# A change to a kernel

A Trainium2 kernel in raw Bass. Each change is traced through the code before it is run; then its result is given, and at the end why.

## The inputs

From the reference program:

~~~python
D_MODEL = 1024
BATCH = 1
SEQ = 256
DEPTH = 2
N_MIXERS = 2
HEAD_DIM = 64
N_HEADS = D_MODEL // HEAD_DIM
ATTN_WIDTH = N_HEADS * HEAD_DIM
ROPE_THETA = 10000.0
NORM_EPS = 1e-6
NSA_KV_HEADS = 2
NSA_GROUP = N_HEADS // NSA_KV_HEADS
NSA_KV_WIDTH = NSA_KV_HEADS * HEAD_DIM
NSA_BRANCHES = 3
CMP_LEN = 32
CMP_STRIDE = 16
CMP_HIDDEN = 256
SLC_LEN = 64
SLC_TOP = 16
WIN_LEN = 512
NSA_IN = ATTN_WIDTH + 6 * NSA_KV_WIDTH + ATTN_WIDTH + NSA_BRANCHES * N_HEADS
SLC_Q_BLOCK = 32
WIN_Q_BLOCK = 128
DIL_PATTERNS = ((128, 1), (512, 4), (2048, 16))
DIL_GROUP_HEADS = (N_HEADS - 2 * (N_HEADS // 3), N_HEADS // 3, N_HEADS // 3)
DIL_IN = 4 * ATTN_WIDTH
DIL_Q_BLOCK = 32
DEPTH_2 = 1
CONV_A_WIDTH = 512
CONV_A_K = 3
DN_HEADS = 8
DN_DK = 128
DN_DV = 128
DN_CONV_K = 5
CHUNK = 64
DN_QK = DN_HEADS * DN_DK
DN_VW = DN_HEADS * DN_DV
N_BRANCH = 2
D_FF = 2816
N_MOD = 9
EPS = 1e-6
IN_COLS = sum(SPLIT_SIZES)
SPLIT_OFFSETS = tuple(int(v) for v in np.cumsum(SPLIT_SIZES)[:-1])
def setup_inputs(seed=0):
    out = dict(first_inputs(seed))
    for name, value in second_inputs(seed + 1).items():
        if name != "x":
            out[name + "_2"] = value
    return out
def setup_inputs(seed=0):
    import zlib
    import numpy as np
    out = dict(_drawn_inputs(seed))
    spreads = {}
    factors = {'norm_g': 3.882,
     'ada_b': 3.415,
     'nsa_pe_k': 8.0,
     'nsa_pe_v': 7.076,
     'nsa_ck_w1': 3.04,
     'nsa_ck_w2': 2.987,
     'norm_ffn1_2': 5.51,
     'norm_mix_2': 2.919,
     'a_log_fwd_2': 2.958,
     'dn_norm_2': 63.535,
     'norm_ffn2_2': 21.918,
     'norm_final_2': 8.697}
    for name, (base, spread) in spreads.items():
        noise = np.random.default_rng([zlib.crc32(name.encode()), seed]).standard_normal(out[name].shape)
        drawn = base * np.exp(spread * noise) if base else spread * noise
        out[name] = jnp.asarray(drawn.astype(out[name].dtype))
    for name, factor in factors.items():
        out[name] = (out[name] * factor).astype(out[name].dtype)
    return out
~~~

## The kernel

This version passes the check below. Parts that the changes do not touch are left out, as marked.

~~~python
from contextlib import ExitStack
import numpy as np
import concourse.bass as bass
from concourse import mybir
P = 128
T = 256
TT = T // P
D = 1024
KC = D // P
NH, DH = 16, 64
G, HG = 2, 8
SCALE = DH ** -0.5
# ... lines 13 to 17 left out
DN_HEADS, DN_D = 8, 128
# ... lines 19 to 25 left out
ACT = mybir.ActivationFunctionType
AX = mybir.AxisListType.X
CHUNKS = 2
UNIT = 512 * CHUNKS
RING = 6
# ... lines 31 to 36 stand in the diff
BESIDE = (("nsa", 4), ("nsa", 5), ("dil", 6), ("dil", 7))
HP = 4
BEHIND = 20
DIL_MASK = ((0, 6, "window"), (6, 11, 4), (11, 16, 16))
N_LEVELS = 6
HALF = P // 2
def constants():
    p = np.arange(P)
    parts, where, at = [], {}, 0
    def add(name, a):
        nonlocal at
        a = np.asarray(a, np.float32).reshape(P, -1)
        parts.append(a)
# ... lines 50 to 87 left out
ADA_ON_PE = (3,)
class Plan:
    def __init__(self, stages):
        self.units = []
        self.count = {"split": 0, "pe": 0, "ada": 0}
        self.outputs = {}
        self.freers = []
        self.pair, self.prev, last = [], [], {}
# ... lines 96 to 98 left out
        for kind, key, lots, freers in stages:
            first = len(self.units)
            consumer = {"ada": "ada", "pe": "pe", "gemm": "split", "ada_mix": None, "beside": None}[kind]
            for i, dmas in enumerate(lots):
                if kind == "ada_mix":
                    consumer = "pe" if key[i] in ADA_ON_PE else "ada"
                elif kind == "beside":
                    consumer = "ada" if key[i][0] == "ada" else "split"
                slot = len(self.units) % RING
                self.slot_total[slot] += 16 * len(dmas)
                self.arrive.append(self.slot_total[slot])
                self.units.append((dmas, consumer, self.count[consumer]))
                self.count[consumer] += 1
            units = list(range(first, len(self.units)))
            if kind == "ada":
                for u in units:
                    self.ada_at[u] = key[1]
            if kind == "ada_mix":
                for n in range(4):
                    self.outputs["ada", n] = (None, [u for u, m in zip(units, key) if m == n])
                self.ada_at.update((u, n) for u, n in zip(units, key) if n not in ADA_ON_PE)
            elif kind == "beside":
                for name in dict.fromkeys(key):
                    mine = [u for u, m in zip(units, key) if m == name]
                    self.outputs[name] = (None if name[0] == "ada" else len(self.freers), mine)
                    if name[0] == "ada":
                        self.ada_at.update((u, name[1]) for u in mine)
                    else:
                        self.add_output(name, freers, last)
            elif kind == "gemm":
                self.outputs[key] = (len(self.freers), units)
                self.add_output(key, freers, last)
# ... lines 131 to 146 left out
    def add_output(self, key, freers, last):
        pair = 3 if key in BESIDE else (1 + sum(p < 2 for p in self.pair)) % 2
        self.freers.append(freers)
        self.pair.append(pair)
        self.prev.append(last.get(pair))
        last[pair] = len(self.freers) - 1
    def free_count(self, eng, tt, o):
        return sum(eng in f[tt] for f in self.freers[:o + 1])
def column_units(w, width_cols, kc_total, kc=CHUNKS):
    lots = []
    for k0 in range(0, kc_total, kc):
        kn = min(kc, kc_total - k0)
        dmas, at = [], 0
        for ap, c0, cn in w:
            dmas.append((ap[k0 * P:(k0 + kn) * P, c0:c0 + cn].rearrange("(k p) n -> p k n", p=P), kn, width_cols, at, cn))
            at += cn
        lots.append(dmas)
# ... lines 164 to 168 left out
Z_AT = 3 * CONV_A + QKV
BA_AT = Z_AT + DN_HEADS * DN_D
GATE_W = 416
def first_stages(A):
# ... lines 173 to 175 left out
    ada0, ada1 = A["ada_w"][0], A["ada_w"][1]
    w, o, ck, cv = A["nsa_w_in"][0], A["nsa_w_out"][0], A["nsa_ck_w1"][0], A["nsa_cv_w1"][0]
    dw, do = A["dil_w_in"][0], A["dil_w_out"][0]
    a2 = A["w_ada_2"][0]
    def ada(n):
        src = (ada0, ada1, a2)[min(n // 6, 2)]
        c = 512 * (n - 6 * min(n // 6, 2))
        return ("ada", ("ada", n), column_units([(src, c, 512)], 512, KC), None)
    def gemm(stage, j, ap, c, n, freers, kc=KC):
        return ("gemm", (stage, j), column_units([(ap, c, n)], n, kc), freers)
    order = (0, 0, 3, 0, 0, 1, 3, 1, 1, 1, 3, 2, 2, 3, 2, 2)
    lots = {n: iter(ada(n)[2]) for n in range(4)}
    s = [("ada_mix", order, [next(lots[n]) for n in order], None)]
    kw_gates = ("gemm", ("nsa", 3), column_units([(w, 1536, 256), (w, 2816, 48)], 304, KC), both)
    def beside(outputs, adas, lead):
        big = [(key, dmas) for key, ap, c in outputs for dmas in column_units([(ap, c, 512)], 512, KC)]
        small = [(("ada", n), dmas) for n in adas for dmas in ada(n)[2]]
        order = []
        for i, unit in enumerate(big):
            order += [unit] + small[lead * i:lead * (i + 1)]
        return ("beside", [key for key, _ in order], [dmas for _, dmas in order], act)
    s += [gemm("nsa", 2, w, 1024, 512, both), ada(4), kw_gates, ada(5)]
    s += [gemm("nsa", 0, w, 0, 512, both), ada(6), gemm("nsa", 1, w, 512, 512, both), ada(7)]
    s += [("pe", ("cmp", 0), column_units([(ck, 0, 256)], 256, 16, 2 * CHUNKS), None),
          ("pe", ("cmp", 1), column_units([(cv, 0, 256)], 256, 16, 2 * CHUNKS), None)]
    s.append(beside([(("nsa", 4 + j), w, 1792 + 512 * j) for j in range(2)], range(8, 12), 2))
# ... lines 202 to 210 stand in the diff
    dve, act = {0: ("dve",), 1: ("dve",)}, {0: ("act",), 1: ("act",)}
    gated = {0: ("gated",), 1: ("gated",)}
    s = []
    def ffn(name, up, down, adas):
        for j in range(FFN_OUTS):
            s.append(("gemm", (name + "_up", j),
                      column_units([(up, 256 * j, 256), (up, D_FF + 256 * j, 256)], 512, KC), dve))
            if j in adas:
# ... lines 219 to 225 stand in the diff
    both = {0: ("dve", "act"), 1: ("dve", "act")}
    s.append(gemm("ba", 0, w, BA_AT, GATE_W, both))
    for j in range(3):
        s.append(gemm("ca", j, w, CONV_A * j, CONV_A, (act, act, dve)[j]))
# ... lines 230 to 243 stand in the diff
    t += turns("qkv", 12, "act") + turns("prod", 2) + turns("cab", 2, "dve") + turns("v", 4) + turns("grow", 1, "act")
    t += turns("y_b", 4, "dve") + turns("merged", 4, "dve")
    return t + turns("norm4", 4, "dve") + turns("ffn2_h", FFN_OUTS, "dve")
def turns(name, n, reader=None):
    return [(name, b, reader or ("act", "dve")[b % 2]) for b in range(n)]
def left_order(last_block):
    names = [("norm0", 4), ("nsa_o", 4), ("norm1", 4), ("dil_o", 4)]
    if last_block == 2:
        names += [("norm2", 4), ("ffn1_h", FFN_OUTS), ("norm3", 4), ("y_a", 2), ("y_b", 4), ("merged", 4),
# ... lines 253 to 265 left out
def build(nc, A, const_ap, out, last_block=2):
    ctx = ExitStack()
    with ctx:
# ... lines 269 to 285 left out
        ada_acc = sb("ada_acc", [P, SUMS, 512])
# ... lines 287 to 304 left out
        bank = [ctx.enter_context(nc.psum_tensor(f"bank{i}", [P, 512], F32))[:, :] for i in range(8)]
# ... lines 306 to 340 left out
        ada_summed = sem("ada_summed")
        mod_ready = sem("mod_ready")
# ... lines 343 to 357 left out
        stages, ada_stage, gemm_stage = first_stages(A)
        if last_block == 2:
            stages += second_stages(A, ada_stage, gemm_stage)
        plan = Plan(stages)
# ... lines 362 to 368 left out
        def turn_count(name, b):
            i = TURN_AT[name, b]
            return sum(e == TURNS[i][2] for n, _, e in TURNS[:i + 1] if n == "norm0" or (n, 0) not in LEFT_AT)
# ... lines 372 to 377 left out
        def stream_to(who, last):
            eng = ENG[who]
            if stream_end[who] is not None:
                last = min(last, stream_end[who])
            while streamed[who] <= last:
                u = streamed[who]
                streamed[who] += 1
                dmas, consumer, v = plan.units[u]
                if consumer == "split":
                    n = dmas[0][1] * dmas[0][2]
                    raw, hi, lo = ring[:, u % RING, 0:n], w_hi[:, v % SPLIT, 0:n], w_lo[:, v % SPLIT, 0:n]
                    if who == "act":
                        await_unit(eng, u)
                        if v >= SPLIT:
                            eng.wait_ge(hi_used, v - SPLIT + 1)
                            e, ordinal = plan.rest_of[plan.split_units[v - SPLIT]]
                            eng.wait_ge(lo_ready[e], ordinal + 1)
                        eng.copy(hi, raw).then_inc(hi_ready, 1)
                    elif who == plan.rest_of[u][0]:
                        eng.wait_ge(hi_ready, v + 1)
                        if v >= SPLIT:
                            eng.wait_ge(parts_used, v - SPLIT + 1)
                        eng.tensor_tensor(lo, raw, hi.bitcast(F32), ALU.subtract).then_inc(lo_ready[who], 1)
                elif consumer == "ada" and who == "dve":
# ... lines 402 to 408 stand in the diff
            v = plan.units[plan.outputs[stage, j][1][-1]][2] + int(more * (KC // 2 // CHUNKS))
            stream_to(who, plan.split_units[min(v, len(plan.split_units) - 1)])
        lefts_used = set()
        def gemm(pe, stage, j, left, ready, n, kc_total=KC):
            for _ in gemm_steps(pe, stage, j, left, ready, n, kc_total):
                pass
# ... lines 415 to 509 left out
        def await_turns_read(eng, name, banks):
# ... lines 511 to 513 left out
            for e in ("dve", "act"):
                last = [b for b in banks if turn_reader(name, b) == e]
                if last:
                    eng.wait_ge(turn_read[e], turn_count(name, last[-1]))
        def ada_step(n, kk):
            dve, link = nc.vector, chain["dve"]
            u = plan.outputs["ada", n][1][kk // CHUNKS]
            acc = ada_acc[:, n % SUMS, :]
            if n >= SUMS and kk == 0 and n - SUMS not in ADA_ON_PE:
                dve.wait_ge(ada_summed, n - SUMS + 1 - sum(a < n - SUMS for a in ADA_ON_PE))
# ... lines 524 to 541 left out
        def ada_beside(n0, i):
            n, kk = n0 + i // 8, i % 8
            ada_step(n, kk)
            if kk % CHUNKS == CHUNKS - 1:
                u = plan.outputs["ada", n][1][kk // CHUNKS]
# ... lines 547 to 559 stand in the diff
                                   start=True, stop=True)
            else:
                for c in range(4):
                    r = 4 * n + c
                    mm = pe.matmul(bank[6][:, c * P:(c + 1) * P], ones, acc[:, c * P:(c + 1) * P],
                                   start=True, stop=False)
                    mm = pe.matmul(bank[6][:, c * P:(c + 1) * P], bias_pick(r), rows[0:120, 2, :],
                                   start=False, stop=True)
            mm.then_inc(ada_summed, 1)
        def ada_direct(pe, n, first, last):
            acc = bank[n][:, 0:16]
            for i, u in enumerate(plan.outputs["ada", n][1]):
                if not first <= i < last:
# ... lines 573 to 584 left out
        def ada_collect_up_to(n):
            while collected[0] < n:
                ada_collect(collected[0])
        def ada_collect(n):
            dve, link = nc.vector, chain["dve"]
# ... lines 590 to 609 stand in the diff
            else:
                row = gate_row[:, layer % 2, 512 * (part % 2):512 * (part % 2) + 512]
                half_ffn = 0.5 if layer in (2, 4) else 1.0
                dve.tensor_scalar(row, bank[6][:, :], half_ffn, None, ALU.mult).then_inc(mod_ready, 1)
        def norm0_pool(pool):
# ... lines 615 to 635 left out
        def norm0_left_dve(dve):
            dve.wait_ge(mod_ready, 4)
# ... lines 638 to 654 left out
        RESIDUALS = ("nsa_out", "dil_out", "ffn1_down", "mix_out", "ffn2_down")
        A_HALF, B_HALF = slice(0, 512), slice(512, D)
        def stat_at(layer, field, tt, gained=False):
            return stat[:, 6 if gained else layer + 1, field, tt:tt + 1]
        def residual_half_dve(dve, layer):
            stage = RESIDUALS[layer]
            for tt in range(TT):
# ... lines 662 to 664 left out
                dve.wait_ge(mod_ready, 6 * layer + 5)
# ... lines 666 to 680 left out
        def residual_tile_dve(dve, layer, tt):
# ... lines 682 to 684 left out
            dve.wait_ge(mod_ready, 6 * layer + 6)
# ... lines 686 to 696 left out
        def square(act, layer, tt, half, gained=False):
# ... lines 698 to 746 left out
        def norm_turn(pe, layer, tt, h):
            name, b = f"norm{layer + 1}", 2 * tt + h
# ... lines 749 to 757 left out
        def shift_left_act(act, layer, tt, h):
            name, b = f"norm{layer + 1}", 2 * tt + h
            act.wait_ge(mod_ready, 6 * layer + 10)
# ... lines 761 to 768 left out
        def split_left_dve(dve, layer, tt, h):
            name, b = f"norm{layer + 1}", 2 * tt + h
# ... lines 771 to 776 left out
        def norm_dve(dve, layer, link):
            last, first = plan.outputs[RESIDUALS[layer], 1][1], plan.outputs[NORMED[layer]][1]
            stream_to("dve", last[-1])
# ... lines 780 to 785 left out
            stream_to("dve", first[1])
            split_left_dve(dve, layer, 1, 0)
            stream_to("dve", first[2])
            split_left_dve(dve, layer, 1, 1)
            stream_to("dve", first[3])
        def norm_act(act, layer):
            last, first = plan.outputs[RESIDUALS[layer], 1][1], plan.outputs[NORMED[layer]][1]
            stream_to("act", last[3])
            square_half_act(act, layer)
            stream_to("act", last[-1])
            square_tile_act(act, layer, 0)
            stream_to("act", first[0])
            shift_left_act(act, layer, 0, 0)
            stream_to("act", first[1])
            shift_left_act(act, layer, 0, 1)
            square_tile_act(act, layer, 1)
            stream_to("act", first[3])
# ... lines 803 to 809 left out
        def into_norm(pe, layer, left, ready, kc_total=KC):
            last = gemm_steps(pe, RESIDUALS[layer], 1, left, ready, 512, kc_total, by_tile=4)
            first = gemm_steps(pe, *NORMED[layer], from_lhs, f"norm{layer + 1}", 512, by_tile=4, hi_first=True)
            tile = 3 * KC
            for _ in range(6 * (kc_total - KC) + tile + TURN_BEHIND[0]):
                next(last)
            norm_turn(pe, layer, 0, 0)
            for _ in last:
# ... lines 818 to 876 left out
        class Attention:
# ... lines 878 to 940 left out
            def dve(self, dve, link, weigh, beside, last_masked, first_half):
                n = len(self.items)
                for p in range(self.steps + 2):
                    if p < self.steps:
                        for i in (2 * p, 2 * p + 1):
                            self.mask(dve, i)
                        dve.wait_ge(self.masked_done, 2 * p + 2)
                        dve.tensor_scalar(self.bias[:, 2 * p:2 * p + 2, :], self.top[:, 2 * p:2 * p + 2, :], -SCALE, None,
                                          ALU.mult).then_inc(self.bias_ready, 1)
                        beside(2 * p)
                        if p == self.steps - 1:
                            last_masked()
                    if 0 <= 2 * p - 1 < n:
                        self.copy_turned(dve, 2 * p - 1)
                    if p == self.steps:
                        first_half()
                    if p < self.steps:
                        beside(2 * p + 1)
                    if p >= 3 and p % 2 == 1:
                        weigh((p - 3) // 2)
# ... lines 961 to 974 left out
            def act(self, act, beside):
                for p in range(self.steps + 1):
# ... lines 977 to 981 left out
                    if p < self.steps:
                        self.exps(act, 2 * p + 1)
                        beside(p)
# ... lines 985 to 1020 left out
        ROPES = [("nsa", 2), ("nsa", 3), ("nsa", 0), ("nsa", 1), ("dil", 0), ("dil", 1), ("dil", 2), ("dil", 3)]
# ... lines 1022 to 1052 left out
        def nsa_dve(dve, link):
# ... lines 1054 to 1086 left out
            stream_end["dve"] = plan.outputs["ada", 7][1][-1]
            rope_parts(dve, ("nsa", 1), lambda tt: gemm_bank("nsa", 1, tt)[:, :], 8)
            stream_end["dve"] = None
            ada_collect_up_to(8)
# ... lines 1091 to 1143 left out
            def weigh(grp):
# ... lines 1145 to 1160 left out
            def first_half():
                dve.wait_ge(o_added, 4)
                gated(0)
            nsa_att.dve(dve, link, weigh, lambda i: ada_beside(8, i), lambda: None, first_half)
            last = nsa_att.groups - 1
            o = nsa_o[:, :, NH - HP:NH, :]
            dve.wait_ge(nsa_att.pv_read, last + 1)
            link(dve.tensor_tensor(o, o, o_part[:, last % 2, :, :, :], ALU.add))
            turned_left_dve(dve, "nsa_o", range(2))
            stream_to("dve", out_units[0])
            dve.wait_ge(o_added, last)
            gated(1)
            stream_to("dve", out_units[2])
            turned_left_dve(dve, "nsa_o", range(2, 4))
            stream_ahead("dve", "nsa_out", 0)
            ada_collect_up_to(12)
        def await_rotation(act, j, tt):
            act.wait_ge(bank_free["dve", tt], plan.free_count("dve", tt, plan.outputs["nsa", j][0]))
        def nsa_act(act):
# ... lines 1180 to 1197 left out
            for j in range(2):
                stream_end["act"] = plan.outputs["ada", 7][1][-1]
# ... lines 1200 to 1210 left out
            stream_to("act", plan.outputs["nsa", 4][1][1])
# ... lines 1212 to 1223 left out
        BESIDE_UNITS = {stage: [u for s, j in BESIDE if s == stage for u in plan.outputs[s, j][1]] for stage in ("nsa", "dil")}
        def beside_act(act, stage, unit, take, z):
            units = BESIDE_UNITS[stage]
            if take:
                take_beside(act, stage, {"nsa": 4, "dil": 6}[stage], z)
            stream_to("act", units[min(unit, len(units) - 1)])
# ... lines 1230 to 1234 left out
        def await_z(dve, stage, half):
# ... lines 1236 to 1238 left out
            for tt in range(TT):
                last = [key for key in BESIDE if key[0] == stage][-1]
                dve.wait_ge(bank_free["act", tt], plan.free_count("act", tt, plan.outputs[last][0]))
# ... lines 1242 to 1251 left out
        def rounded_halves_act(act, name, units, stage, z):
            stream_to("act", units[1])
            turned_left_act(act, name, range(2))
            silu_z_rest(act, stage, z)
            stream_to("act", units[2])
            turned_left_act(act, name, range(2, 4))
            stream_to("act", units[3])
        def nsa_pool(pool):
# ... lines 1260 to 1262 left out
            stream_end["pool"] = plan.outputs["ada", 7][1][-1]
# ... lines 1264 to 1266 left out
            for grp in range(nsa_att.groups - 1):
                stream_to("pool", units[min(grp + 2, len(units) - 1)])
# ... lines 1269 to 1276 left out
            stream_to("pool", units[-1])
# ... lines 1278 to 1293 left out
        def nsa_pe(pe):
            def project(j, n=512):
                gemm(pe, "nsa", j, from_lhs, "norm0", n)
            project(2)
            ada_sum(pe, 4)
            project(3, 304)
            ada_sum(pe, 5)
# ... lines 1301 to 1311 left out
            ada_sum(pe, 6)
            project(1)
            ada_sum(pe, 7)
            for kv in range(2):
                pe.wait_ge(blocks_ready, kv + 1)
                if kv == 0:
                    pe.wait_ge(mod_ready, 8)
# ... lines 1319 to 1349 left out
            pe.wait_ge(mod_ready, 8)
# ... lines 1351 to 1377 left out
            for n in range(8, 12):
                ada_sum(pe, n)
            into_norm(pe, 0, from_lhs, "nsa_o")
        dil = Space(nsa_rope_end)
        dil_q, dil_k, dil_v = [dil.take(TT, NH, DH) for _ in range(3)]
        dil_z = dil.take(TT, D)
        dil_qT, dil_kT = dil.take(KC, T), dil.take(KC, T)
        dil_o = dil.take(TT, NH, DH)
        lse, lse_e = dil.take(TT, NH), dil.take(TT, NH)
        lse_top, lse_sum, alpha_den = [dil.take(TT) for _ in range(3)]
        alpha = dil.take(TT, 3)
# ... lines 1389 to 1391 left out
        def dil_item(h):
            return (lambda tt: dil_qT[head_rows(h), h // 2, tt * P:(tt + 1) * P],
                    lambda: dil_kT[head_rows(h), h // 2, :], dil_mask(h), lambda kt: dil_v[:, kt, h, :])
        dil_att = Attention("dil_att", Space(0), dil.take(4, 3 * P), [dil_item(h) for h in range(NH)])
        lse_shifted, lse_exp = sem("lse_shifted"), sem("lse_exp")
# ... lines 1397 to 1409 stand in the diff
                weight = dil_att.rden[:, grp, :, :].rearrange("p t (h o) -> p t h o", o=1)
                dve.tensor_tensor(dil_o[:, :, HP * grp:HP * (grp + 1), :], dil_att.results(grp),
                                  weight.broadcast_to([P, TT, HP, DH]), ALU.mult).then_inc(dil_att.pv_read, 1)
            def shift_tops():
                tops = dil_att.top.rearrange("p h t -> p t h")
# ... lines 1415 to 1417 left out
            def group_weights():
                dve.wait_ge(dil_att.exp_done, NH)
                dve.wait_ge(lse_exp, 1)
                link(dve.tensor_tensor(lse_e, lse_e, dil_att.den.rearrange("p h t -> p t h"), ALU.mult))
# ... lines 1422 to 1432 left out
            def gated(half):
                await_z(dve, "dil", half)
# ... lines 1435 to 1439 left out
                            ins = dve.scalar_tensor_tensor(o, o, alpha[:, tt, i:i + 1], dil_z[:, tt, a * DH:b * DH],
                                                           ALU.mult, ALU.mult)
                ins.then_inc(o_ready, 1)
            out_units = plan.outputs["dil_out", 0][1]
            def first_half():
# ... lines 1445 to 1451 stand in the diff
            gated(1)
# ... lines 1453 to 1458 stand in the diff
                    await_output(act, "dil", j, tt)
                    act.copy(dil_v[:, tt, 8 * (j - 4):8 * (j - 4) + 8, :], gemm_bank("dil", j, tt).rearrange(
                        "p (h d) -> p h d", d=DH)).then_inc(bank_free["act", tt], 1)
                if j == 4:
# ... lines 1463 to 1465 left out
            dil_att.act(act, lambda p: beside_act(act, "dil", p + 2, p == 4, dil_z))
            act.wait_ge(lse_shifted, 1)
            act.activation(lse_e, lse, ACT.Exp, scale=SCALE).then_inc(lse_exp, 1)
            silu_z(act, "dil", dil_z)
            rounded_halves_act(act, "dil_o", plan.outputs["dil_out", 0][1], "dil", dil_z)
        def dil_pool(pool):
            for j, d in enumerate((dil_q, dil_q, dil_k, dil_k)):
                rope_add(pool, ("dil", j), lambda tt: [d[:, tt, 8 * (j % 2):8 * (j % 2) + 8, :]], 8)
            stream_ahead("pool", "dil", 7, 0)
            residual_half_pool(pool, 1)
            rstd_pool(pool, 1)
        def dil_pe(pe):
# ... lines 1478 to 1484 stand in the diff
                if j == 5:
# ... lines 1486 to 1498 stand in the diff
        first_gain, last_gain = dil_z[:, 0, :], gate_row[:, 1, :]
        GAINS = {1: (first_gain, 1, gained), 4: (last_gain, 2, result)}
        silu_done, h_ready = sem("silu_done"), sem("h_ready")
        ffn = Space(0)
        up_a, up_h = ffn.take(2, TT, 256), ffn.take(2, TT, 256)
        assert ffn.at <= UP_AT and UP_AT + 2 * FC * T <= ARENA
# ... lines 1505 to 1515 stand in the diff
                            await_turn(dve, name + "_h", j - 2)
# ... lines 1517 to 1528 stand in the diff
                if j < FFN_OUTS:
                    for tt in range(TT):
                        await_output(act, name + "_up", j, tt)
                        act.activation(up_a[:, j % 2, tt, :], gemm_bank(name + "_up", j, tt)[:, 0:256],
# ... lines 1533 to 1544 stand in the diff
                        pe.wait_ge(bank_free["dve", tt], plan.free_count("dve", tt, o))
                    turn(pe, name + "_h", j - 1, [(up_h[:, (j - 1) % 2, tt, h * P:(h + 1) * P], P, P, h * T + tt * P)
                                                  for h in range(2) for tt in range(TT)])
            gemm(pe, name + "_down", 0, from_up, name + "_h", 512, kc_total=FC)
        def from_up(k, tt):
# ... lines 1550 to 1600 left out
        g_ready, g_summed, g_cum_ready = sem("g_ready"), sem("g_summed"), sem("g_cum_ready")
# ... lines 1602 to 1632 left out
        def stream_part(who, i, unit):
            stream_to(who, plan.outputs[PROJECTIONS[i]][1][unit])
        def mix_dve(dve, link):
# ... lines 1636 to 1678 left out
            dve.tensor_copy(g_off, bank[6][:, 32:48]).then_inc(g_cum_ready, 1)
# ... lines 1680 to 1717 left out
            for b in range(4):
# ... lines 1719 to 1724 left out
                    src = turn_bank("v", b).rearrange("p (h d) -> p h d", h=4)
                ins = dve.tensor_tensor(v_hat[:, tt, hh:hh + 4, :], src,
                                        k_len[:, tt, hh:hh + 4].rearrange("p (h o) -> p h o", o=1).broadcast_to([P, 4, DN_D]),
                                        ALU.mult)
                if turn_reader("v", b) == "dve":
                    ins.then_inc(turn_read["dve"], 1)
# ... lines 1731 to 1737 stand in the diff
                    s = sig[:, tt, 0, 512 * j:512 * (j + 1)]
                    dve.tensor_tensor(s, s, gemm_bank("a_out", j, tt)[:, :], ALU.mult).then_inc(bank_free["dve", tt], 1)
            delta_dve(dve, link)
            b_units, m_units = plan.outputs["b_out", 0][1], plan.outputs["mix_out", 0][1]
            stream_to("dve", b_units[2])
            turned_left_dve(dve, "y_b", (2, 3))
            dve.wait_ge(d["y"], 2 * DN_HEADS)
            for j in range(2):
# ... lines 1746 to 1754 left out
                stream_to("dve", m_units[2 * j + 1])
# ... lines 1756 to 1760 left out
        def mix_act(act):
# ... lines 1762 to 1782 left out
            for tt in range(TT):
                act.wait_ge(bank_free["dve", tt], plan.free_count("dve", tt, o))
                act.activation(beta[:, tt, :], gemm_bank("ba", 0, tt)[:, 0:16], ACT.Sigmoid)
                act.activation(sig[:, tt, 0, 0:GATE_W - 32], gemm_bank("ba", 0, tt)[:, 32:GATE_W],
# ... lines 1787 to 1820 left out
            for j in range(4):
                at = GATE_W * (j + 1) - 32
                for tt in range(TT):
                    await_output(act, "gate", j, tt)
                    act.activation(sig_all[:, tt, at:at + GATE_W], gemm_bank("gate", j, tt)[:, 0:GATE_W],
# ... lines 1826 to 1829 left out
            stream_to("act", b_units[2])
# ... lines 1831 to 1834 left out
            stream_to("act", m_units[1])
            turned_left_act(act, "merged", (2, 3))
            stream_to("act", m_units[3])
# ... lines 1838 to 1865 left out
        def mix_pe(pe):
# ... lines 1867 to 1873 left out
            for i in range(1, 7):
                steps = gemm_steps(pe, *PROJECTIONS[i], from_lhs, "norm3", GATE_W if i == 6 else 512)
# ... lines 1876 to 1880 left out
            for j in range(3):
                gemm(pe, "ca", j, from_lhs, "norm3", 512)
            pe.wait_ge(g_ready, 1)
            pe.wait_ge(mod_ready, 24)
# ... lines 1885 to 1905 left out
            for tt in range(TT):
                mm = pe.transpose(bank[7][:, T + tt * 16:T + tt * 16 + 16], qk_rows[0:16, tt * P:(tt + 1) * P],
                                  ident[0:16, 0:16])
            mm.then_inc(qk_turned, 1)
            for b in range(2):
# ... lines 1911 to 1928 stand in the diff
            delta_pe(pe)
            pe.wait_ge(d["y"], DN_HEADS)
            pe.wait_ge(d["u_far"], 2 * ROUNDS)
            turn_tokens(pe, "y_b", lambda tt, c: y_b[:, tt, c, :], [0])
            pe.wait_ge(d["o_scaled"], 2 * ROUNDS)
# ... lines 1934 to 2005 left out
            return mm
        def delta_pe(pe):
            for tt in range(TT):
                for e in ("dve", "act"):
# ... lines 2010 to 2016 stand in the diff
                    if r and a == 0:
                        pe.wait_ge(d["o_scaled"], at_lane(r - 1, n))
                    for dr in range(2):
                        c = dr * DN_HEADS + head(r, n, a)
                        mm = pe.matmul(rows_bank(L, a)[:, dr * T:(dr + 1) * T], ident[0:16, c:c + 1].broadcast_to([16, P]),
# ... lines 2022 to 2121 left out
        def delta_dve(dve, link):
# ... lines 2123 to 2125 left out
            for r in range(ROUNDS):
# ... lines 2127 to 2201 left out
                for n, L in enumerate(lanes):
                    h = head(r, n)
                    if (r, n) == (ROUNDS - 1, 1):
                        stream_end["dve"] = None
                        stream_to("dve", plan.outputs["b_out", 0][1][0])
# ... lines 2207 to 2218 left out
        def delta_act(act):
            b_units = plan.outputs["b_out", 0][1]
            stream_end["act"] = None
            for r in range(ROUNDS):
# ... lines 2223 to 2255 left out
                for n, L in enumerate(lanes):
# ... lines 2257 to 2263 left out
                    if r == ROUNDS - 1:
                        if n == 0:
                            stream_to("act", b_units[0])
                        else:
                            turned_left_act(act, "y_b", (0, 1))
                            stream_to("act", b_units[1])
        def delta_pool(pool):
            for r in range(ROUNDS):
# ... lines 2272 to 2281 left out
                                           ALU.mult).then_inc(d["level"], 1)
                for n in range(2):
                    h = head(r, n)
                    pool.wait_ge(d["mean"], at_lane(r, n))
                    pool.tensor_tensor(y_r[:, h:h + 2, :], y_ms[:, h:h + 2, :],
# ... lines 2287 to 2293 stand in the diff
            ffn_dve(dve, "ffn2", 4)
            final_dve(dve, link)
        def second_act(act):
            ffn_act(act, "ffn1")
            norm_act(act, 2)
            for i, name in enumerate(("a_log_fwd_2", "a_log_bwd_2", "dt_bias_fwd_2", "dt_bias_bwd_2")):
                act.dma_start(head_row[:, 8 * i:8 * i + 8], A[name][0].partition_broadcast(P)).then_inc(rows_in, 16)
            act.dma_start(dn_gain, A["dn_norm_2"][0].partition_broadcast(P)).then_inc(rows_in, 16)
# ... lines 2302 to 2304 left out
            act.dma_start(last_gain, A["norm_final_2"].partition_broadcast(P)).then_inc(gain_in, 16)
            ffn_act(act, "ffn2")
            final_act(act)
        def second_pool(pool):
            stream_ahead("pool", "ffn1_up", FFN_OUTS - 1, 0)
            residual_half_pool(pool, 2)
            rstd_pool(pool, 2)
            stream_ahead("pool", "ca", 2, 0)
            mix_pool(pool)
# ... lines 2314 to 2320 stand in the diff
            for _ in gemm_steps(pe, "ffn2_down", 1, from_up, "ffn2_h", 512, FC, by_tile=4):
                pass
        def final_dve(dve, link):
            gain, _, result = GAINS[4]
            stream_to("dve", plan.outputs["ffn2_down", 1][1][-1])
# ... lines 2326 to 2331 left out
        def final_act(act):
            _, _, result = GAINS[4]
            last = plan.outputs["ffn2_down", 1][1]
            stream_to("act", last[3])
            square_half_act(act, 4)
            stream_to("act", last[-1])
# ... lines 2338 to 2345 left out
        def _(sp):
            for u, (dmas, consumer, _) in enumerate(plan.units):
                if u >= RING:
# ... lines 2349 to 2352 left out
                    else:
                        sp.wait_ge({"pe": pe_units, "ada": ada_units}[who], ordinal + 1)
# ... lines 2355 to 2363 left out
        def _(act):
            at = 0
            for ap, n in param_rows(A):
                act.dma_start(rows[at:at + n, 0, :], ap).then_inc(params_in, 16)
                at += n
            act.dma_start(rows[0:120, 1, :], A["conv_dn_2"][0].rearrange("k (r c) -> (k r) c", c=P)).then_inc(params_in, 16)
            act.dma_start(rows[0:24, 2, :], A["ada_b"][0].rearrange("(r c) -> r c", c=P)).then_inc(params_in, 16)
            act.dma_start(rows[24:48, 2, :], A["ada_b"][1].rearrange("(r c) -> r c", c=P)).then_inc(params_in, 16)
            act.dma_start(rows[48:120, 2, :], A["b_ada_2"][0].rearrange("(r c) -> r c", c=P)).then_inc(params_in, 16)
            act.dma_start(const[:, 0:FIRST_CONST], const_ap[:, 0:FIRST_CONST]).then_inc(params_in, 16)
            act.dma_start(x[:, :, :], A["x"][0].rearrange("(t p) d -> p t d", p=P)).then_inc(x_in, 16)
# ... lines 2375 to 2378 left out
            for twice in range(2):
                act.dma_start(w2k[:, :, twice, :], A["nsa_ck_w2"][0].rearrange("(c p) d -> p c d", p=P)).then_inc(w2_in, 16)
            act.dma_start(w2v, A["nsa_cv_w2"][0].rearrange("(c p) d -> p c d", p=P)).then_inc(w2_in, 16)
# ... lines 2382 to 2386 left out
            act.dma_start(first_gain, A["final_g"].partition_broadcast(P)).then_inc(gain_in, 16)
# ... lines 2388 to 2390 left out
        def _(pool):
            pool.wait_ge(params_in, 16 * (len(param_rows(A)) + 5))
# ... lines 2393 to 2397 left out
        def _(dve):
# ... lines 2399 to 2405 left out
            stream_to("dve", plan.outputs["ada", 0][1][1])
            norm0_dve(dve, link)
            stream_to("dve", plan.outputs["ada", 2][1][-1])
            ada_collect_up_to(4)
# ... lines 2410 to 2418 left out
        def _(pe):
            pe.wait_ge(params_in, 16 * (len(param_rows(A)) + 5))
# ... lines 2421 to 2427 left out
            ada_sum(pe, 0)
            ada_direct(pe, 3, 1, 3)
            ada_sum(pe, 1)
            ada_direct(pe, 3, 3, 4)
            ada_sum(pe, 2)
# ... lines 2433 to 2436 left out
def param_rows(A):
    def r(ap):
        return ap.rearrange("(r c) -> r c", c=P)
    return [(r(A["c"][0]), 8), (r(A["c_2"][0]), 8), (r(A["norm_g"][0]), 8), (r(A["norm_g"][1]), 8),
            (r(A["norm_ffn1_2"][0]), 8), (r(A["norm_mix_2"][0]), 8), (r(A["norm_ffn2_2"][0]), 8),
            (A["nsa_pe_k"][0].rearrange("(r a) d -> r (a d)", a=2), 16),
            (A["nsa_pe_v"][0].rearrange("(r a) d -> r (a d)", a=2), 16),
            (A["conv_a_2"][0].rearrange("k (r c) -> (k r) c", c=P), 12)]
# ... lines 2445 to 2450 left out
_INS = ["x", "c", "norm_g", "ada_w", "ada_b", "nsa_w_in", "nsa_pe_k", "nsa_pe_v", "nsa_ck_w1", "nsa_ck_w2",
        "nsa_cv_w1", "nsa_cv_w2", "nsa_w_out", "dil_w_in", "dil_w_out", "final_g", "c_2", "w_ada_2", "b_ada_2",
        "norm_ffn1_2", "w_ffn1_up_2", "w_ffn1_down_2", "norm_mix_2", "w_in_2", "conv_a_2", "conv_dn_2",
        "a_log_fwd_2", "dt_bias_fwd_2", "a_log_bwd_2", "dt_bias_bwd_2", "dn_norm_2", "w_a_out_2", "w_b_out_2",
        "w_out_2", "norm_ffn2_2", "w_ffn2_up_2", "w_ffn2_down_2", "norm_final_2"]
# ... lines 2456 to 2472 left out
~~~

## The check

Each version is built for the chip and then run in the instruction-level simulator with its race detector on. The run must end, and the outputs must be finite and agree with the reference within bounds. A version can fail by a data race, a semaphore race, a deadlock, NaN or inf, wrong values, a read of memory that it has not written, or a refusal by the build. The simulator fills memory that was never written with NaN and refuses most reads of bytes that still belong to an earlier tile.

## Change 1, to the kernel above

~~~diff
--- before.py
+++ after.py
@@ -31,6 +31,9 @@
 SPLIT = 4
 POOL_STAGES = ()
 SUMS = 4
+FFN_ADAS = {"ffn1": {j: 15 + j for j in range(1, 9)}, "ffn2": {1: 28, 2: 29}}
+TOGETHER = range(12, 16)
+COLLECTED_BEFORE = {13: 12, 25: 24, 26: 25, 27: 26, **{n: n - 1 for n in range(17, 24)}, 29: 28}
 TURN_IN_UNIT = 12
 TURN_BEHIND = (16, 10, 4)
 NORMED = (("dil", 0), ("ffn1_up", 0), ("qkv", 0), ("ffn2_up", 0))
@@ -202,9 +205,9 @@
     s += [gemm("nsa_out", j, o, 512 * j, 512, gated) for j in range(2)]
     for j in range(6):
         s.append(gemm("dil", j, dw, 512 * j, 512, dve if j < 4 else act))
-        if j:
-            s.append(ada(11 + j))
-    s.append(beside([(("dil", 6 + j), dw, 512 * (6 + j)) for j in range(2)], range(17, 19), 1))
+        if j >= 4:
+            s.append(ada(8 + j))
+    s.append(beside([(("dil", 6 + j), dw, 512 * (6 + j)) for j in range(2)], range(14, 16), 1))
     s += [gemm("dil_out", j, do, 512 * j, 512, gated) for j in range(2)]
     return s, ada, gemm
 def second_stages(A, ada, gemm):
@@ -219,7 +222,7 @@
                 s.append(ada(adas[j]))
         for j in range(2):
             s.append(gemm(name + "_down", j, down, 512 * j, 512, gated, FC))
-    ffn("ffn1", A["w_ffn1_up_2"][0], A["w_ffn1_down_2"][0], {j: 17 + j for j in range(2, 7)})
+    ffn("ffn1", A["w_ffn1_up_2"][0], A["w_ffn1_down_2"][0], FFN_ADAS["ffn1"])
     w = A["w_in_2"][0]
     for j in range(6):
         s.append(gemm("qkv", j, w, 3 * CONV_A + 512 * j, 512, act))
@@ -230,14 +233,16 @@
     for j in range(2):
         s += [gemm("z", j, w, Z_AT + 512 * j, 512, act), ada(24 + j)]
     for j in range(4):
-        s += [gemm("gate", j, w, BA_AT + GATE_W * (j + 1), GATE_W, act), ada(26 + j)]
+        s += [gemm("gate", j, w, BA_AT + GATE_W * (j + 1), GATE_W, act)]
+        if j < 2:
+            s.append(ada(26 + j))
     for j in range(2):
         s.append(gemm("a_out", j, A["w_a_out_2"][0], 512 * j, 512, dve, CONV_A // P))
     for j in range(2):
         s.append(gemm("b_out", j, A["w_b_out_2"][0], 512 * j, 512, dve))
     for j in range(2):
         s.append(gemm("mix_out", j, A["w_out_2"][0], 512 * j, 512, gated))
-    ffn("ffn2", A["w_ffn2_up_2"][0], A["w_ffn2_down_2"][0], {})
+    ffn("ffn2", A["w_ffn2_up_2"][0], A["w_ffn2_down_2"][0], FFN_ADAS["ffn2"])
     return s
 def second_turns():
     t = turns("norm2", 4, "dve") + turns("ffn1_h", FFN_OUTS, "dve") + turns("norm3", 4, "dve")
@@ -402,7 +407,7 @@
                     n = plan.ada_at[u]
                     part = plan.outputs["ada", n][1].index(u)
                     if part == 0 and n >= SUMS:
-                        ada_collect_up_to(n)
+                        ada_collect_up_to(COLLECTED_BEFORE.get(n, n))
                     for kk in range(CHUNKS * part, CHUNKS * (part + 1)):
                         ada_step(n, kk)
         def stream_ahead(who, stage, j, more=1):
@@ -547,13 +552,17 @@
                 assert all(plan.units[v][1] != "ada" and plan.rest_of.get(v, "-")[0] != "dve"
                            for v in range(streamed["dve"], u))
                 streamed["dve"] = u + 1
+        def sum_columns(n):
+            if n in TOGETHER:
+                return bank[7][:, 4 * (n % 6):4 * (n % 6) + 4]
+            return bank[n] if n < SUMS else bank[7]
         def ada_sum(pe, n):
             _, units = plan.outputs["ada", n]
             pe.wait_ge(ada_units, plan.units[units[-1]][2] + 1)
             if n >= SUMS:
-                pe.wait_ge(mod_ready, n)
+                pe.wait_ge(mod_ready, min(TOGETHER) if n in TOGETHER else n)
             acc = ada_acc[:, n % SUMS, :]
-            sums = bank[n] if n < SUMS else bank[7]
+            sums = sum_columns(n)
             if n % 6 < 4:
                 for c in range(4):
                     mm = pe.matmul(sums[:, c:c + 1], acc[:, c * P:(c + 1) * P], ones[:, 0:1],
@@ -590,20 +599,23 @@
             assert collected[0] == n, n
             collected[0] += 1
             layer, part = n // 6, n % 6
-            sums = (bank[n] if n < SUMS else bank[7])[:, 0:4]
+            sums = sum_columns(n)[:, 0:4]
             if n in ADA_ON_PE:
                 dve.wait_ge(pe_units, plan.units[plan.outputs["ada", n][1][-1]][2] + 1)
                 dve.wait_ge(mod_ready, n)
                 link(dve.tensor_reduce(mod_tmp[:, :], bank[n][:, 0:16].rearrange("p (i c) -> p c i", c=4), AX, ALU.add))
                 sums = mod_tmp[:, :]
             else:
-                dve.wait_ge(ada_summed, n + 1 - sum(a < n for a in ADA_ON_PE))
+                last = max(TOGETHER) if n in TOGETHER else n
+                dve.wait_ge(ada_summed, last + 1 - sum(a < last for a in ADA_ON_PE))
             half = slice(4 * (part % 2), 4 * (part % 2) + 4)
             bias = cols[:, 2, 4 * n:4 * n + 4]
             if part < 2:
                 dve.tensor_tensor(mod_shift[:, layer, half], sums, bias, ALU.add).then_inc(mod_ready, 1)
             elif part < 4:
                 gain = cols[:, 0, 16 + 8 * layer + half.start:16 + 8 * layer + half.stop]
+                if n in TOGETHER:
+                    dve.wait_ge(mod_ready, n)
                 link(dve.tensor_tensor(mod_tmp[:, :], sums, bias, ALU.add))
                 dve.scalar_tensor_tensor(mod_scale[:, layer, half], mod_tmp[:, :], 1.0, gain,
                                          ALU.add, ALU.mult).then_inc(mod_ready, 1)
@@ -1397,13 +1409,10 @@
         def dil_dve(dve, link):
             for j in range(4):
                 rope_parts(dve, ("dil", j), lambda tt: gemm_bank("dil", j, tt)[:, :], 8)
-                if j:
-                    ada_collect_up_to(11 + j)
             stream_ahead("dve", "dil", 4)
             read_turns("dve", "dil_q", lambda b: dil_qT[:, 2 * b:2 * b + 2, :].rearrange("p c t -> p (c t)"), range(4))
-            stream_to("dve", plan.outputs["ada", 16][1][-1])
+            stream_to("dve", plan.outputs["ada", 13][1][-1])
             read_turns("dve", "dil_k", lambda b: dil_kT[:, 2 * b:2 * b + 2, :].rearrange("p c t -> p (c t)"), range(4))
-            ada_collect_up_to(17)
             def weigh(grp):
                 dil_att.reciprocal(dve, grp, link)
                 dve.wait_ge(dil_att.pv_done, HP * (grp + 1))
@@ -1445,7 +1454,7 @@
                 group_weights()
                 dve.wait_ge(dil_att.pv_read, 2)
                 gated(0)
-            dil_att.dve(dve, link, weigh, lambda i: ada_beside(17, i), shift_tops, first_half)
+            dil_att.dve(dve, link, weigh, lambda i: ada_beside(14, i), shift_tops, first_half)
             dve.wait_ge(dil_att.pv_read, dil_att.groups)
             turned_left_dve(dve, "dil_o", range(2))
             stream_to("dve", out_units[0])
@@ -1453,6 +1462,7 @@
             stream_to("dve", out_units[2])
             turned_left_dve(dve, "dil_o", range(2, 4))
             stream_ahead("dve", "dil_out", 0, 0)
+            ada_collect_up_to(16)
         def dil_act(act):
             for j in (4, 5):
                 for tt in range(TT):
@@ -1478,7 +1488,6 @@
             for j in range(6):
                 if j:
                     gemm(pe, "dil", j, from_lhs, "norm1", 512)
-                    ada_sum(pe, 11 + j)
                 if j == 4:
                     pe.wait_ge(rope_done, 12)
                     turn_tokens(pe, "dil_q", lambda tt, c: dil_q[:, tt, 2 * c:2 * c + 2, :].rearrange("p h d -> p (h d)"), range(4))
@@ -1486,13 +1495,15 @@
                     pe.wait_ge(rope_done, 16)
                     turn_tokens(pe, "dil_k", lambda tt, c: dil_k[:, tt, 2 * c:2 * c + 2, :].rearrange("p h d -> p (h d)"), range(4))
             await_turns_read(pe, "dil_k", range(4))
-            pe.wait_ge(mod_ready, 17)
+            pe.wait_ge(mod_ready, 12)
             await_banks(pe, "dil", 4)
             await_banks(pe, "dil", 5)
             products = beside_products(pe, "dil", (6, 7), "norm1", 12)
             dil_att.pe(pe, products, 108 - BEHIND)
             by_halves(pe, "dil_out", "dil_o", 2, lambda tt, c: dil_o[:, tt, 2 * c:2 * c + 2, :].rearrange("p h d -> p (h d)"),
                       products)
+            for n in range(12, 16):
+                ada_sum(pe, n)
             into_norm(pe, 1, from_lhs, "dil_o")
         gained = dil_q.rearrange("p t h d -> p t (h d)")
         result = Space(UP_AT + 2 * FC * T).take(TT, D)
@@ -1505,11 +1516,13 @@
         def up_pair(b):
             return [u[:, 2 * b:2 * b + 2, :].rearrange("p c t -> p (c t)") for u in (up_hi, up_lo)]
         FFN_AT = {"ffn1": 0, "ffn2": 1}
-        def ffn_dve(dve, name, layer, adas=()):
+        def ffn_dve(dve, name, layer):
             base = 2 * FFN_OUTS * FFN_AT[name]
             for j in range(FFN_OUTS + 1):
                 if j < FFN_OUTS:
                     stream_ahead("dve", name + "_up", j)
+                    if j - 2 in FFN_ADAS[name]:
+                        ada_collect_up_to(FFN_ADAS[name][j - 2] + 1)
                     for tt in range(TT):
                         dve.wait_ge(silu_done, base + 2 * j + tt + 1)
                         if j >= 2:
@@ -1517,12 +1530,8 @@
                         dve.tensor_tensor(up_h[:, j % 2, tt, :], up_a[:, j % 2, tt, :],
                                           gemm_bank(name + "_up", j, tt)[:, 256:512],
                                           ALU.mult).then_inc(bank_free["dve", tt], 1)
-                if 0 <= j - 1 < len(adas):
-                    ada_collect_up_to(adas[j - 1] + 1)
                 if j >= 1:
                     turned_left_dve(dve, name + "_h", [j - 1], up_pair)
-            if adas:
-                ada_collect_up_to(adas[-1] + 1)
             residual_half_dve(dve, layer)
         def ffn_act(act, name):
             for j in range(FFN_OUTS + 1):
@@ -1533,12 +1542,12 @@
                                        ACT.Silu).then_inc(silu_done, 1)
                 if j >= 1:
                     turned_left_act(act, name + "_h", [j - 1], up_pair)
-        def ffn_pe(pe, name, norm, adas=()):
+        def ffn_pe(pe, name, norm):
             for j in range(FFN_OUTS + 1):
                 if 0 < j < FFN_OUTS:
                     gemm(pe, name + "_up", j, from_lhs, norm, 512)
-                if j < len(adas):
-                    ada_sum(pe, adas[j])
+                if j - 1 in FFN_ADAS[name]:
+                    ada_sum(pe, FFN_ADAS[name][j - 1])
                 if j >= 1:
                     o = plan.outputs[name + "_up", j - 1][0]
                     for tt in range(TT):
@@ -1731,7 +1740,7 @@
                 else:
                     link.mark(ins)
             stream_ahead("dve", "a_out", 0, 0)
-            ada_collect_up_to(30)
+            ada_collect_up_to(28)
             for j in range(2):
                 for tt in range(TT):
                     await_output(dve, "a_out", j, tt)
@@ -1911,18 +1920,18 @@
                 turn(pe, "cab", b, [(ca_b[:, tt, (2 * b + h) * P:(2 * b + h + 1) * P], P, P, h * T + tt * P)
                                     for h in range(2) for tt in range(TT)])
             gemm(pe, "z", 0, from_lhs, "norm3", 512)
-            pe.wait_ge(g_cum_ready, 1)
-            ada_sum(pe, 24)
             pe.wait_ge(qkv_ready, 12)
             for b in range(4):
                 tt, hh = b // 2, 4 * (b % 2)
                 turn(pe, "v", b, [(vT[:, hh + h, tt * P:(tt + 1) * P], P, P, h * P) for h in range(4)])
             turn(pe, "grow", 0, [(g_cum[:, tt, :], P, 16, tt * P) for tt in range(TT)])
             gemm(pe, "z", 1, from_lhs, "norm3", 512)
-            ada_sum(pe, 25)
+            pe.wait_ge(g_cum_ready, 1)
+            ada_sum(pe, 24)
             for j in range(4):
                 gemm(pe, "gate", j, from_lhs, "norm3", GATE_W)
-                ada_sum(pe, 26 + j)
+                if j < 3:
+                    ada_sum(pe, 25 + j)
             for j in range(2):
                 gemm(pe, "a_out", j, lambda k, tt: [y[:, k, tt * P:(tt + 1) * P] for y in (y_a_hi, y_a_lo)], "y_a", 512,
                      kc_total=CONV_A // P)
@@ -2010,7 +2019,7 @@
                     pe.wait_ge(bank_free[e, tt], plan.free_count(e, tt, plan.outputs["a_out", 1][0]))
             await_turns_read(pe, "grow", [0])
             await_turns_read(pe, "v", range(4))
-            pe.wait_ge(mod_ready, 30)
+            pe.wait_ge(mod_ready, 28)
             for r in range(ROUNDS):
                 for n, a in ORDER:
                     L = lanes[n]
@@ -2287,7 +2296,7 @@
                                        C("minus_half").rearrange("p (o i) -> p o i", o=1).broadcast_to([P, 2, TT]),
                                        ALU.pow).then_inc(d["rms"], 1)
         def second_dve(dve, link):
-            ffn_dve(dve, "ffn1", 2, range(17, 24))
+            ffn_dve(dve, "ffn1", 2)
             norm_dve(dve, 2, link)
             mix_dve(dve, link)
             norm_dve(dve, 3, link)
@@ -2314,7 +2323,7 @@
             residual_half_pool(pool, 4)
             rstd_pool(pool, 4)
         def second_pe(pe):
-            ffn_pe(pe, "ffn1", "norm2", range(17, 24))
+            ffn_pe(pe, "ffn1", "norm2")
             into_norm(pe, 2, from_up, "ffn1_h", FC)
             mix_pe(pe)
             ffn_pe(pe, "ffn2", "norm4")
~~~

### Trace

1. The diff in order.
- Constants: `FFN_ADAS` (ffn1: 16..23 at j=1..8; ffn2: 28, 29 at j=1, 2), `TOGETHER` = 12..15, `COLLECTED_BEFORE`.
- `first_stages`: ada 12 after dil 4, ada 13 after dil 5; beside carries 14, 15 (was 17, 18).
- `second_stages`: ada 16..23 in ffn1, 26 and 27 after gate 0 and 1, 28 and 29 in ffn2.
- `stream_to`: the collect bound before part 0.
- `sum_columns`: bank 7, columns 4*(n%6) for 12..15. `ada_sum` and `ada_collect` use it, with changed waits.
- `dil_dve`, `dil_pe`: collects and sums moved to the end; wait 17 becomes 12.
- `ffn_dve`, `ffn_act` context, `ffn_pe`: sums and collects by `FFN_ADAS`.
- mix: collect 30 becomes 28; `ada_sum` 24..27 shifted by one GEMM; `mod_ready` 30 becomes 28.

2. Units of ada order. Each ada has KC/CHUNKS = 4 units. The order in the stream is 12, 13, 14, 15, 16..23, 24, 25, 26, 27, 28, 29, ascending, so `ada_units` ordinals match. The beside list has 8 big units and 8 small, lead 1: `order += [unit] + small[i:i+1]`, so 14 gets 4 units and 15 gets 4. `ada_beside(14, i)` gives n = 14 + i//8, kk = i%8, for 16 values of i. DVE calls `beside(2p)` and `beside(2p+1)` for p < steps. With 16 heads, steps is 8 if two items go per step, so i = 0..15, the same count as for 17, 18 before. It matches.

3. Accumulator slots: `ada_acc[:, n % SUMS]`, SUMS = 4. Ada 12..15 occupy slots 0..3. Slots 0..3 last held 8..11. `ada_step` waits `ada_summed >= n - SUMS + 1 - 1` at kk==0: for 12, 8; the increment count after sum of 8 is 8 (0,1,2,4,5,6,7,8). Correct. Those waits are met by PE's sums 8..11 at the end of `nsa_pe`, before dil.
For 16: wait for the sum of 12, count 12. That sum is in PE program order before `into_norm(pe, 1, ...)`. Ada 16's unit lies after ffn1_up 1.

4. `stream_to` collects. For 12: `COLLECTED_BEFORE.get(12,12)` = 12; already collected at the nsa end. For 13: 12. For 14, 15: units taken by `ada_beside`; were `stream_to` to reach them, get(14)=14 would collect 12, which waits for `ada_summed` 15, deadlocking. `stream_to("dve", plan.outputs["ada", 13][1][-1])` stops before the beside. `stream_ahead("dve", "dil", 4)` with more=1 reaches the split unit KC//2//CHUNKS = 2 past dil 4's last split, that is, the second unit of dil 5; ada 12's units lie between, so they are streamed. `ada_beside` steps set `streamed["dve"] = u+1` and assert no ada or DVE rest before u. Later `stream_to("dve", out_units[0])` comes after the beside units. `first_half` calls run at p == steps, before `beside`? At p == steps no beside remains, all 16 done. Is `weigh` or `turned_left` streaming inside? `stream_to` there would be to out_units, beyond all 16 units. Closed as far as printed.

5. Does `ada_step` for 13..15 demand something not yet signalled? 13 needs `ada_summed` 9, 14 needs 10, 15 needs 11. All from the sums 8..11. Closed. For 12 the DVE overwrites slot 0 while PE sum 8 has signalled; good.

6. `ada_sum` for 12..15 in `dil_pe`: each waits on `ada_units` for its last unit and `mod_ready >= 12`. `mod_ready` 12 comes from `ada_collect_up_to(12)` at the end of `nsa_dve`. n % 6 = 0..3, all below 4, so the column form writes `sums[:, c:c+1]` at bank 7 columns 0..15. Is each matmul start=True a problem? A `start` clears the bank's has_written bits, not the data, so columns of 12 survive sums of 13 as the Trainium skill's PSUM page describes. Each column sum is a single matmul or a sequential group; no interleaving. Closed.

7. Is bank 7 free at that point, and does the DVE read it while PE writes? The collects wait for the last: `ada_summed >= 15 + 1 - 1 = 15`, so DVE reads only after all four sums. Count: sums 0,1,2,4..15 are 15. Right. Bank 7's other users in dil: `BESIDE` pair 3 gives bank 6/7 perhaps for the beside GEMM outputs (pair = 3), so banks 6 and 7 hold dil 6 and 7 halves. In nsa, the same arrangement: `for n in range(8, 12): ada_sum(pe, n)` follows the attention there, with beside (4, 5), each waiting `mod_ready >= n`. There, ada_sum(8) to bank 7 followed by_halves-like products. In dil, is bank 7's last reader (ACT `silu_z_rest` of dil 7) finished before `ada_sum(12)`? `by_halves(pe, "dil_out", "dil_o", 2, ..., products)` turns `dil_o`, which DVE produces in `gated(half)` after `await_z`, which for half 1 waits `bank_free["act"]` up to the last BESIDE key for both tt. So PE waiting on `o_ready` implies ACT has read dil 7. Good: the by_halves must read o after gated(1). `silu_z` reads the bank? await_z covers bank_free of it.

8. Is the turned bank of `dil_o` or `norm2` bank 7? Turns use some bank left out; with ada_sum placed right before `into_norm(pe, 1)` the shape equals the nsa case, where collects happen at `ada_collect_up_to(12)` after `stream_ahead("dve", "nsa_out", 0)`. In dil, `stream_ahead("dve","dil_out",0,0)` then `ada_collect_up_to(16)`. PE's ada_sum needs `ada_units` of 15, done in attention. Next PE user of bank 7: `into_norm` has `norm_turn` and GEMM dil_out/ffn1_up by pair (0 or 1, banks by pair). Then `ada_sum(16)` waits `mod_ready >= 16`, after the four collects. Closed on the printed lines.

9. The collect of 14 and 15 in `part < 4` form: `link(dve.tensor_tensor(mod_tmp...))`, then `scalar_tensor_tensor` reading `mod_tmp`. The second collect rewrites `mod_tmp` while the first's STT may still read; the added `dve.wait_ge(mod_ready, n)` for n=15 waits for 15 increments, including 14's STT. For n=14 waits 14: collects 12 and 13 done. Earlier uses of `mod_tmp` were by 9, ordered by waits on `ada_summed`. Closed.

For 20, 21 (parts 2, 3 of layer 3): ada_sum(21) waited `mod_ready >= 21`, so `ada_summed` for 21 implies 20's STT done. 26, 27: the same with 27.

10. Consumers of `mod_ready`. Layer 1's norm (norm2) is shift by `6*layer+10` = 16: needs 12..15; `shift_left_act` for layer 1 waits 16. Residual for dil_out, layer 1: waits `6*1+5` = 11 and 12: gates 10, 11, present. Before, 17 was required for nothing in this residual. Wait `pe.wait_ge(mod_ready, 12)` in place of 17 is about bank 6 being collected; DVE's collect 11 is the increment 12. Correct. ffn1_down residual layer 2: waits 17, 18 for gates 16, 17, collected in ffn1. norm4 ... layer 2: shift waits 22 and needs 18..21; done. mix_out residual layer 3: 23, 24: gates 22, 23. Layer 3 norm: 28, needs 24..27. ffn2_down layer 4: 29, 30.

11. Gate rows. `gate_row[:, layer % 2, ...]`: part 4, 5 of n: 10, 11 → layer 1; 16, 17 → layer 2 slot 0; 22, 23 → layer 3 slot 1; 28, 29 → layer 4 slot 0. Writers: 16, 17 are collected in ffn1, after dil residual (layer 1, slot 1); slot 0's layer 0 readers ended. 22, 23 in slot 1 are written in ffn1 after the layer 1 residual. 28, 29 overwrite slot 0 in ffn2 after layer 2's residual. `last_gain = gate_row[:, 1, :]` is slot 1, written by ACT's DMA in `second_act` before `ffn_act(ffn2)`; layer 3's gate is the last in slot 1. Writing 28/29 to slot 0 does not touch it. Closed.

12. For n%6 >= 4, `ada_sum` writes bank 6 and `ada_collect` reads `bank[6][:, :]`: 16, 17 and 22, 23 in ffn1 and 28, 29 in ffn2, the last a new place. The matmul `bank[6][:, c*P:...]` needs bank 6 free of other data. What uses bank 6 or 7 in ffn2? Turns of `ffn2_h` go through turn banks; ffn1_h has the same shape, and ffn1 earlier held ada_sum of 17..23, including 22, 23 on bank 6 but also 17 on it. Before ffn2, bank 6 was used in delta (rows_bank, lanes). Who orders delta's readers of bank 6 before `ada_sum(28)`? It runs at ffn2 j=2, after the whole of delta, mix_out and norm4, whose operands depend on y of all heads. Delta readers on DVE and ACT precede y or `o_scaled`. `d["y"]` waited to 2*DN_HEADS by DVE. Closed through the data chain.

13. ffn_pe loop: for j=0: nothing; j=1: gemm up 1, then j-1 = 0 not in. j=2: gemm up 2, ada_sum(FFN_ADAS[1]) = 16. Last: j=9: sum(23) at j-1=8. FFN_OUTS = 2816/256 = 11, so j reaches 11. Units of 16 lie after up 1 in the stream; PE at j=2 has gemm up 2, after them. Fine.

ffn_dve: at j, `stream_ahead(up j)` runs with more=1 to 2 split units past up j, hence ada of up j when j in adas is streamed at j. At j=1: streams 16. `COLLECTED_BEFORE.get(16,16)` = 16: done. At j=2: stream_ahead up 2 meets ada 17, get→16; no collect. At j=3: `stream_ahead` meets 18 (→17): collects 16 there, which waits for `ada_summed` of 16 by PE at j=2. Could PE at j=2 be waiting on DVE? PE j=2 needs up 2's split, streamed at DVE j=2, up_h turn of j=1 afterwards. PE turn for j-1=0 at PE j=1 needs DVE j=0. Gemm up 2 needs up 0's bank freed by DVE j=0. Fine. Ada 16 units steps done at j=1. Then sum 17 waits mod_ready 17, given at DVE j=3; PE j=3 comes: gemm up 3 (units streamed at DVE j=3, with stream order up 3 after ada 17 and ada 18 after up 3). But stream_ahead up 2 with more=1 at j=2 covers two units of up 3. At j=3 stream_to walks remaining up 3, then ada 18 part 0 collects 17−1=16 only. Good: needs PE sum 16 only.

14. ada 18's `ada_step` wait: sum of 14. 20 at j=5: wait for sum 16, collected already. 24: get(24)=24: collects 23 if not, done at ffn_dve j=10 (j-2=8): collects 24. Closed.

15. DVE j=3 collect `FFN_ADAS[1]+1 = 17`, already. Last j=10: collect to 24, waiting for sum 23 at PE j=9. PE j=9 sum 23 waits mod_ready 23, by DVE j=9. Fine.

For ffn2: j=1 ada 28: get(28)=28, done by `ada_collect_up_to(28)`. At j=2, 29 →28. DVE j=3 collects 29 (sum of 28 at PE j=2), j=4 collects 30. PE sum 29 at j=3 waits mod_ready 29. Fine.

16. Mix: 24 and 25 after z0, z1; 26, 27 after gates 0, 1. PE sums: 24 after z 1, 25 after gate 0, 26 after gate 1, 27 after gate 2. DVE: 25→24, no collect; 26→25 collects 24 (PE after z 1; split of z 1 precedes in the stream, gate 0 precedes 26). 27→26 collects 25, needing PE gate 0, whose units precede. Sum 25 on PE precedes gate 1. Fine. Sum 24 waits `mod_ready` 24 and writes bank 7; sums 24..27 all have n%6<4, so bank 7 only; `pe.wait_ge(g_cum_ready, 1)` protected the bank 6 read `bank[6][:, 32:48]` or the bank 7 contents. With sums delayed, what else sits in bank 7 between? `pe.transpose(bank[7][:, T + tt*16 ...])`, qk_turned, precedes the "cab" turns: its reader must finish before sum 24, and the same was needed with sum 24 after z 0. The `g_cum_ready` wait still stands before sum 24. Turns "v" and "grow" now run before it without g_cum_ready. "grow" transposes `g_cum[:, tt, :]`, a product that `tensor_copy(g_off, bank[6][:, 32:48]).then_inc(g_cum_ready)` signals or closes. Question: who now orders PE's read of `g_cum` after its write? Previously `g_cum_ready` was waited before "grow"; now `qkv_ready >= 12` and the helper `turn`'s own waits stand between. `turn` is left out, as is the writer of `g_cum` around 1660 to 1680.

17. Test that. `qkv_ready` 12 is signalled by conv work on qkv (lines left out), possibly on DVE after the g_off copy: `mix_dve` line 1679 precedes 1680 to 1717, which are left out, and the `v_hat` loop follows. If any of the 12 increments is a later DVE instruction, g_cum's write is behind it. If qkv_ready comes from ACT or Pool, no order exists except incidental dependency. The printed lines do not name its engine. The v turns read `vT`, freed by turns read; `turn` for "grow" may wait on turn banks freed by DVE reading "v" (reader alternates act, dve for 4 blocks): a turn bank reused after v's dve-read b=1 or 3 implies DVE passed line 1679, because v_hat follows in DVE order. With few turn banks, "grow" at one past "v" 3 reuses the bank of an earlier turn, whose reader may be DVE. Earlier turns prod (act, dve) and cab (dve) matter too: TURNS order is qkv, prod, cab, v, grow.

18. The move of the wait looks deliberate, and the author moved it with the sum because bank 6/7 guarding was its purpose; yet `grow` reading `g_cum` right after is the one place where a guard may be lost. The semaphore's name, "g_cum_ready", and its attachment to the g_off copy suggest that it covers both. DVE at line 1679 runs soon after ba's softplus and PE's cumulative sums (`pe.wait_ge(g_ready, 1)`, bank 6), well before z 0 ends; but timing is no order for the detector. An increment by completion on the DVE plus a later PE wait on a DVE semaphore through v or the turn read would give the order.

19. Weighing. The collect, slot, bank and gate-row arithmetic all closes. The riskiest new access is PE's "grow" turn of `g_cum` ahead of `g_cum_ready`; it is closed if `qkv_ready` or the turn bank's wait stands behind the g_off copy, in lines left out. Nothing printed shows it broken: `mix_dve` issues the copy at 1679 before its v work. A second risk is bank 7 at the dil sums, closed by `await_z` ahead of the gated halves. The forecast leans to a pass, with a data race on `g_cum` as the likeliest failure.

Verdict before the run: it passes the check (chance of passing: 62 in 100).

### Result

The version deadlocked.

~~~text
DeadlockException: Deadlock detected!
simulate(): machine quiescent with 33 timeline(s) still parked — deadlock:
  core 0 I-11319: parked on SemWait { wait: SyncWait { sync_type: semaphore, id: 132, ant_name: Some("mod_ready"), wait_mode: sem_ge_imm, wait_value: Some(27), wait_reg: None }, receive_overhead_ns: 29 }
  core 0 I-2565: parked on SemWait { wait: SyncWait { sync_type: semaphore, id: 110, ant_name: Some("hi_used"), wait_mode: sem_ge_imm, wait_value: Some(199), wait_reg: None }, receive_overhead_ns: 4 }
  core 0 I-3371: parked on SemWait { wait: SyncWait { sync_type: semaphore, id: 222, ant_name: Some("delta_blocks"), wait_mode: sem_ge_imm, wait_value: Some(1), wait_reg: None }, receive_overhead_ns: 35 }
[cut]
~~~

## Trying a fix

The printed waits are cut, but two of them close a cycle. The wait `mod_ready` 27 is PE's `ada_sum(pe, 27)`, which stands after gate 2. It needs ada 26 collected. `COLLECTED_BEFORE[27]` is 26, so streaming ada 27 collects only 25, and 26 waits for `ada_collect_up_to(28)`, behind `stream_ahead("dve", "a_out", 0, 0)`. The wait `hi_used` 199 is ACT's `v - SPLIT + 1` with v = 202. There are 202 split units before `a_out` 0, so v = 202 is its first, and it needs gate 3's first unit used. PE issues gate 3 only after sum 27. The line `if j < 3:` set it off. Sum 27 must not hold gate 3. Moving it behind gate 3 keeps DVE's order, whereas an earlier collect would rest on left-out streaming.

~~~diff
--- before.py
+++ after.py
@@ -1931,6 +1931,7 @@
             for j in range(4):
                 gemm(pe, "gate", j, from_lhs, "norm3", GATE_W)
-                if j < 3:
+                if j < 2:
                     ada_sum(pe, 25 + j)
+            ada_sum(pe, 27)
             for j in range(2):
                 gemm(pe, "a_out", j, lambda k, tt: [y[:, k, tt * P:(tt + 1) * P] for y in (y_a_hi, y_a_lo)], "y_a", 512,
~~~

PE now runs gate 3 without `mod_ready` 27, so the two `a_out` 0 units find their slots free. DVE then collects 26, PE sums 27, and DVE collects 27 before the `a_out` products and the delta wait on 28. The sums in ffn1 and ffn2 follow the GEMM whose slots the stream needs, so they do not repeat the slip. Hidden until now are sums 28 and 29 on bank 6 in ffn2, after the delta part. A race there is the main risk. Chance of passing: 77 in 100.

The patched version passed the check.

The check passed, which confirms the cycle and that nothing it tests lay hidden behind it; the patched version was not run on a chip. The patch cures the fault. It gives up having sum 27 issued ahead of gate 3. The cause's "an earlier collect would rest on left-out streaming" is too strong: the printed `stream_to`, called on gate 3's last unit before the collect, would supply that streaming and be another place to mend. DVE's own parked wait is cut from the message, and the lines that give the rests of `a_out` 0's units to an engine are left out, so that DVE stands in `stream_ahead("dve", "a_out", 0, 0)` behind ACT's copy is inferred from the printed order and borne out by the pass.

## Why change 1 failed

A wait's increment must not lie behind work that needs something the waiting engine does only after that wait. The rule comes from the code and the message. Before the change the sum ahead of gate 3 was 28, and streaming ada 28, which stood before gate 3, collected 27 for it by the default bound. A chip would hang too: the Trainium skill's hang page lists unsatisfiable semaphore waits as a cause.

The trace in hindsight. Step 16 went wrong. It took "27→26 collects 25, needing PE gate 0, whose units precede" and ended "Fine". Those collects are right, and so is what it says of the order of sums 24 and 25. It never asked which instruction gives the last sum, `ada_sum(pe, 25 + j)` at j = 2, its count. The printed order of `stream_ahead("dve", "a_out", 0, 0)` and `ada_collect_up_to(28)` already raised that question.

Step 19's "The collect, slot, bank and gate-row arithmetic all closes" rests on step 16 and is false for the collects. Step 10 wrote norm4 for layer 2, whose norm is norm3 by `f"norm{layer + 1}"`; its counts for that layer hold.

Steps 16 to 19 suspected a race on `g_cum` before `g_cum_ready`. Those lines also stand in the patched version, where the detector raised nothing; a chip was not run.

To carry over. When a change makes collects lag and moves the matching sums later, find for every sum, the last in the series included, which instruction gives its awaited count. Then check that the operand streaming ahead of that instruction does not need PE work behind the sum, counting the `SPLIT` slots.
